# Rescheduling of the adaptive-modulation (w_ada) matmul pairs over the attention items of both layers, with the matching wait thresholds

A Trainium2 kernel in raw Bass, reviewed for correctness before it was run.

## The reference

~~~python
import jax
import jax.numpy as jnp
from jax import lax
import numpy as np
D_MODEL = 1024
BATCH = 1
SEQ = 256
DEPTH = 2
GRID_W = 64
CTX_LEN = 256
MLA_HEADS = 8
MLA_NOPE = 64
MLA_ROPE = 32
MLA_V = 64
MLA_Q_LORA = 256
MLA_KV_LORA = 128
MLA_SCALE = (MLA_NOPE + MLA_ROPE) ** -0.5
NA_HEADS = 4
NA_HEAD_DIM = 64
NA_WIN_R = 8
NA_WIN_C = 16
NA_COL_BLOCK = 16
NA_KEY_COLS = 32
NA_SCALE = NA_HEAD_DIM ** -0.5
FT_GROUPS = 4
FT_GROUP_DIM = 64
N_EXPERTS = 16
N_GROUPS = 4
EXPERTS_PER_GROUP = N_EXPERTS // N_GROUPS
TOP_K = 2
EXPERT_FF = 256
ROPE_THETA = 10000.0
NORM_EPS = 1e-6
Q_BLOCK = 128
NEG_INF = -1e30
N_BRANCH = 3
MLA_WIDTH = MLA_HEADS * MLA_V
NA_WIDTH = NA_HEADS * NA_HEAD_DIM
FT_WIDTH = FT_GROUPS * FT_GROUP_DIM
IN_SPLITS = (MLA_Q_LORA, MLA_KV_LORA, MLA_ROPE, NA_WIDTH, NA_WIDTH, NA_WIDTH, FT_WIDTH)
IN_WIDTH = sum(IN_SPLITS)
kernel_name = 'hybrid_mla_natten_fnet_groupmoe_block'
def rmsnorm(x, g):
    xf = x.astype(jnp.float32)
    y = xf * lax.rsqrt(jnp.mean(xf * xf, axis=-1, keepdims=True) + NORM_EPS)
    return (y * g.astype(jnp.float32)).astype(x.dtype)
def split_cols(a, sizes):
    return jnp.split(a, [int(o) for o in np.cumsum(sizes)[:-1]], axis=-1)
def axial_rope_tables(n_tok):
    n_freq = MLA_ROPE // 4
    inv_freq = ROPE_THETA ** (-jnp.arange(n_freq, dtype=jnp.float32) / n_freq)
    t = jnp.arange(n_tok, dtype=jnp.int32)
    row = (t // GRID_W).astype(jnp.float32)
    col = (t % GRID_W).astype(jnp.float32)
    ang = jnp.concatenate([row[:, None] * inv_freq, col[:, None] * inv_freq], axis=-1)
    return jnp.cos(ang), jnp.sin(ang)
def apply_rope(x, cos, sin):
    xf = x.astype(jnp.float32)
    half = xf.shape[-1] // 2
    x1, x2 = xf[..., :half], xf[..., half:]
    return jnp.concatenate([x1 * cos - x2 * sin, x2 * cos + x1 * sin], axis=-1).astype(x.dtype)
def dense_block_attention(q, k, v, scale):
    b, nq, h, dk = q.shape
    dv = v.shape[-1]
    nb = nq // Q_BLOCK
    qb = q.reshape(b, nb, Q_BLOCK, h, dk).transpose(1, 0, 2, 3, 4)
    def one_block(qblk):
        s = jnp.einsum('bqhd,bkhd->bhqk', qblk, k, preferred_element_type=jnp.float32) * scale
        p = jax.nn.softmax(s, axis=-1).astype(v.dtype)
        return jnp.einsum('bhqk,bkhd->bqhd', p, v)
    o = lax.map(one_block, qb)
    return o.transpose(1, 0, 2, 3, 4).reshape(b, nq, h, dv)
def mla_q(q_lat, q_norm_g, w_q_up, cos, sin):
    b, n, _ = q_lat.shape
    q = (rmsnorm(q_lat, q_norm_g) @ w_q_up).reshape(b, n, MLA_HEADS, MLA_NOPE + MLA_ROPE)
    if cos is None:
        return q
    q_nope, q_pe = q[..., :MLA_NOPE], q[..., MLA_NOPE:]
    return jnp.concatenate([q_nope, apply_rope(q_pe, cos[:, None, :], sin[:, None, :])], axis=-1)
def mla_kv(kv_lat, k_rope, kv_norm_g, w_kv_up, cos, sin):
    b, n, _ = kv_lat.shape
    kv = (rmsnorm(kv_lat, kv_norm_g) @ w_kv_up).reshape(b, n, MLA_HEADS, MLA_NOPE + MLA_V)
    k_nope, v = kv[..., :MLA_NOPE], kv[..., MLA_NOPE:]
    if cos is not None:
        k_rope = apply_rope(k_rope, cos, sin)
    k_pe = jnp.broadcast_to(k_rope[:, :, None, :], (b, n, MLA_HEADS, MLA_ROPE))
    return jnp.concatenate([k_nope, k_pe], axis=-1), v
def neighborhood_attention(q, k, v, k_ctx, v_ctx, rpb):
    b, s, hn, d = q.shape
    rows = s // GRID_W
    wr = min(NA_WIN_R, rows)
    n_cb = GRID_W // NA_COL_BLOCK
    r = jnp.arange(rows)
    row_idx = jnp.clip(r - wr // 2, 0, rows - wr)[:, None] + jnp.arange(wr)
    cb = jnp.arange(n_cb)
    col_idx = jnp.clip(cb * NA_COL_BLOCK - NA_WIN_C // 2, 0, GRID_W - NA_KEY_COLS)[:, None] + jnp.arange(NA_KEY_COLS)
    qcol = cb[:, None] * NA_COL_BLOCK + jnp.arange(NA_COL_BLOCK)
    win_start = jnp.clip(qcol - NA_WIN_C // 2, 0, GRID_W - NA_WIN_C)
    col_mask = (col_idx[:, None, :] >= win_start[..., None]) & (col_idx[:, None, :] < win_start[..., None] + NA_WIN_C)
    kg = k.reshape(b, rows, GRID_W, hn, d)[:, row_idx[:, None, :, None], col_idx[None, :, None, :]]
    vg = v.reshape(b, rows, GRID_W, hn, d)[:, row_idx[:, None, :, None], col_idx[None, :, None, :]]
    qg = q.reshape(b, rows, n_cb, NA_COL_BLOCK, hn, d)
    s_loc = jnp.einsum('brcqhd,brcwkhd->brchqwk', qg, kg, preferred_element_type=jnp.float32) * NA_SCALE
    dr_idx = row_idx - r[:, None] + (NA_WIN_R - 1)
    dc_idx = jnp.clip(col_idx[:, None, :] - qcol[:, :, None], -(NA_WIN_C - 1), NA_WIN_C - 1) + (NA_WIN_C - 1)
    bias = rpb.astype(jnp.float32)[:, dr_idx[:, None, None, :, None], dc_idx[None, :, :, None, :]]
    bias = jnp.transpose(bias, (1, 2, 0, 3, 4, 5))
    s_loc = jnp.where(col_mask[None, None, :, None, :, None, :], s_loc + bias[None], NEG_INF)
    s_loc = s_loc.reshape(b, rows, n_cb, hn, NA_COL_BLOCK, wr * NA_KEY_COLS)
    s_ctx = jnp.einsum('brcqhd,bkhd->brchqk', qg, k_ctx, preferred_element_type=jnp.float32) * NA_SCALE
    p = jax.nn.softmax(jnp.concatenate([s_loc, s_ctx], axis=-1), axis=-1).astype(v.dtype)
    n_loc = wr * NA_KEY_COLS
    p_loc = p[..., :n_loc].reshape(b, rows, n_cb, hn, NA_COL_BLOCK, wr, NA_KEY_COLS)
    p_ctx = p[..., n_loc:]
    o = jnp.einsum('brchqwk,brcwkhd->brcqhd', p_loc, vg) + jnp.einsum('brchqk,bkhd->brcqhd', p_ctx, v_ctx)
    return o.reshape(b, s, hn, d)
def fourier_mix(u):
    b, n, _ = u.shape
    ug = u.reshape(b, n, FT_GROUPS, FT_GROUP_DIM).astype(jnp.float32)
    f = jnp.fft.fft2(ug, axes=(1, 3), norm='ortho').real
    return f.reshape(b, n, FT_WIDTH).astype(u.dtype)
def merge_branches(h, o_a, o_b, o_c, w_gate, b_gate, w_br_mla, w_br_na, w_br_ft, w_out):
    g = jax.nn.sigmoid(h @ w_gate + b_gate)
    g_a, g_b, g_c = jnp.split(g, N_BRANCH, axis=-1)
    m = g_a * (o_a @ w_br_mla) + g_b * (o_b @ w_br_na) + g_c * (o_c @ w_br_ft)
    return m @ w_out
def to_heads(t):
    return t.reshape(t.shape[0], t.shape[1], NA_HEADS, NA_HEAD_DIM)
def token_mixers(h_lat, h_ctx, cos, sin, w_in, q_norm_g, w_q_up, kv_norm_g, w_kv_up, rpb,
                 w_gate, b_gate, w_br_mla, w_br_na, w_br_ft, w_out, need_ctx):
    b, s, _ = h_lat.shape
    pl = split_cols(h_lat @ w_in, IN_SPLITS)
    pc = split_cols(h_ctx @ w_in, IN_SPLITS)
    q_l = mla_q(pl[0], q_norm_g, w_q_up, cos, sin)
    k_l, v_l = mla_kv(pl[1], pl[2], kv_norm_g, w_kv_up, cos, sin)
    k_c, v_c = mla_kv(pc[1], pc[2], kv_norm_g, w_kv_up, None, None)
    o_a = dense_block_attention(q_l, jnp.concatenate([k_l, k_c], axis=1),
                                jnp.concatenate([v_l, v_c], axis=1), MLA_SCALE).reshape(b, s, MLA_WIDTH)
    na_kc, na_vc = to_heads(pc[4]), to_heads(pc[5])
    o_b = neighborhood_attention(to_heads(pl[3]), to_heads(pl[4]), to_heads(pl[5]), na_kc, na_vc, rpb).reshape(b, s, NA_WIDTH)
    o_c = fourier_mix(pl[6])
    y_lat = merge_branches(h_lat, o_a, o_b, o_c, w_gate, b_gate, w_br_mla, w_br_na, w_br_ft, w_out)
    if not need_ctx:
        return y_lat, None
    n_c = h_ctx.shape[1]
    q_c = mla_q(pc[0], q_norm_g, w_q_up, None, None)
    oc_a = dense_block_attention(q_c, k_c, v_c, MLA_SCALE).reshape(b, n_c, MLA_WIDTH)
    oc_b = dense_block_attention(to_heads(pc[3]), na_kc, na_vc, NA_SCALE).reshape(b, n_c, NA_WIDTH)
    oc_c = fourier_mix(pc[6])
    y_ctx = merge_branches(h_ctx, oc_a, oc_b, oc_c, w_gate, b_gate, w_br_mla, w_br_na, w_br_ft, w_out)
    return y_lat, y_ctx
def grouped_moe(h, router_w, router_bias, w_g, w_u, w_d):
    b, n, _ = h.shape
    scores = jax.nn.sigmoid(jnp.einsum('bnd,de->bne', h, router_w, preferred_element_type=jnp.float32))
    sel = scores + router_bias.astype(jnp.float32)
    grp_score = lax.top_k(sel.reshape(b, n, N_GROUPS, EXPERTS_PER_GROUP), TOP_K)[0].sum(-1)
    grp_mask = jax.nn.one_hot(jnp.argmax(grp_score, axis=-1), N_GROUPS, dtype=jnp.bool_)
    exp_mask = jnp.repeat(grp_mask, EXPERTS_PER_GROUP, axis=-1)
    _, top_idx = lax.top_k(jnp.where(exp_mask, sel, -jnp.inf), TOP_K)
    top_w = jnp.take_along_axis(scores, top_idx, axis=-1)
    top_w = top_w / jnp.sum(top_w, axis=-1, keepdims=True)
    gate = jnp.sum(jax.nn.one_hot(top_idx, N_EXPERTS, dtype=jnp.float32) * top_w[..., None], axis=-2)
    hid = jax.nn.silu(jnp.einsum('bnd,edf->bnef', h, w_g)) * jnp.einsum('bnd,edf->bnef', h, w_u)
    hid = hid * gate[..., None].astype(h.dtype)
    return jnp.einsum('bnef,efd->bnd', hid, w_d)
def setup_inputs(seed: int = 0) -> dict:
    key = jax.random.key(seed)
    ks = jax.random.split(key, 32)
    cnt = [0]
    def nrm(shape, scale):
        k = ks[cnt[0]]
        cnt[0] += 1
        return jax.random.normal(k, shape, jnp.float32) * scale
    D = D_MODEL
    L = DEPTH
    return {
        'x': nrm((BATCH, SEQ, D), 1.0),
        'c': nrm((BATCH, D), 1.0),
        'ctx': nrm((BATCH, CTX_LEN, D), 1.0),
        'c_ctx': nrm((D,), 1.0),
        'w_ada': nrm((L, D, 6 * D), 0.5 * D ** -0.5),
        'b_ada': nrm((L, 6 * D), 0.02),
        'norm1_g': 1.0 + nrm((L, D), 0.05),
        'norm2_g': 1.0 + nrm((L, D), 0.05),
        'w_in': nrm((L, D, IN_WIDTH), D ** -0.5),
        'q_norm_g': 1.0 + nrm((L, MLA_Q_LORA), 0.05),
        'w_q_up': nrm((L, MLA_Q_LORA, MLA_HEADS * (MLA_NOPE + MLA_ROPE)), MLA_Q_LORA ** -0.5),
        'kv_norm_g': 1.0 + nrm((L, MLA_KV_LORA), 0.05),
        'w_kv_up': nrm((L, MLA_KV_LORA, MLA_HEADS * (MLA_NOPE + MLA_V)), MLA_KV_LORA ** -0.5),
        'na_rpb': nrm((L, NA_HEADS, 2 * NA_WIN_R - 1, 2 * NA_WIN_C - 1), 0.1),
        'w_gate': nrm((L, D, N_BRANCH * D), D ** -0.5),
        'b_gate': nrm((L, N_BRANCH * D), 0.02),
        'w_br_mla': nrm((L, MLA_WIDTH, D), MLA_WIDTH ** -0.5),
        'w_br_na': nrm((L, NA_WIDTH, D), NA_WIDTH ** -0.5),
        'w_br_ft': nrm((L, FT_WIDTH, D), FT_WIDTH ** -0.5),
        'w_out': nrm((L, D, D), D ** -0.5),
        'router_w': nrm((D, N_EXPERTS), D ** -0.5),
        'router_bias': nrm((N_EXPERTS,), 0.01),
        'w_e_gate': nrm((L, N_EXPERTS, D, EXPERT_FF), D ** -0.5),
        'w_e_up': nrm((L, N_EXPERTS, D, EXPERT_FF), D ** -0.5),
        'w_e_down': nrm((L, N_EXPERTS, EXPERT_FF, D), EXPERT_FF ** -0.5),
        'final_norm_g': 1.0 + nrm((D,), 0.05),
    }
def reference(x, c, ctx, c_ctx, w_ada, b_ada, norm1_g, norm2_g, w_in, q_norm_g, w_q_up, kv_norm_g,
              w_kv_up, na_rpb, w_gate, b_gate, w_br_mla, w_br_na, w_br_ft, w_out, router_w, router_bias,
              w_e_gate, w_e_up, w_e_down, final_norm_g):
    cos, sin = axial_rope_tables(x.shape[1])
    silu_c = jax.nn.silu(c)
    silu_cc = jax.nn.silu(c_ctx)
    x_lat, x_ctx = x, ctx
    for l in range(DEPTH):
        need_ctx = l < DEPTH - 1
        mod = silu_c @ w_ada[l] + b_ada[l]
        mod_c = silu_cc @ w_ada[l] + b_ada[l]
        sh1, sc1, g1, sh2, sc2, g2 = jnp.split(mod[:, None, :], 6, axis=-1)
        csh1, csc1, cg1, csh2, csc2, cg2 = jnp.split(mod_c, 6, axis=-1)
        h_lat = rmsnorm(x_lat, norm1_g[l]) * (1.0 + sc1) + sh1
        h_ctx = rmsnorm(x_ctx, norm1_g[l]) * (1.0 + csc1) + csh1
        y_lat, y_ctx = token_mixers(h_lat, h_ctx, cos, sin, w_in[l], q_norm_g[l], w_q_up[l], kv_norm_g[l],
                                    w_kv_up[l], na_rpb[l], w_gate[l], b_gate[l], w_br_mla[l], w_br_na[l],
                                    w_br_ft[l], w_out[l], need_ctx)
        x_lat = x_lat + g1 * y_lat
        h_lat = rmsnorm(x_lat, norm2_g[l]) * (1.0 + sc2) + sh2
        x_lat = x_lat + g2 * grouped_moe(h_lat, router_w, router_bias, w_e_gate[l], w_e_up[l], w_e_down[l])
        if need_ctx:
            x_ctx = x_ctx + cg1 * y_ctx
            h_ctx = rmsnorm(x_ctx, norm2_g[l]) * (1.0 + csc2) + csh2
            x_ctx = x_ctx + cg2 * grouped_moe(h_ctx, router_w, router_bias, w_e_gate[l], w_e_up[l], w_e_down[l])
    return rmsnorm(x_lat, final_norm_g)
_drawn_inputs = setup_inputs
def setup_inputs(seed=0):
    import zlib
    import numpy as np
    out = dict(_drawn_inputs(seed))
    spreads = {}
    factors = {'q_norm_g': 6.754, 'kv_norm_g': 8.0, 'na_rpb': 8.0, 'b_gate': 5.925}
    for name, (base, spread) in spreads.items():
        noise = np.random.default_rng([zlib.crc32(name.encode()), seed]).standard_normal(out[name].shape)
        drawn = base * np.exp(spread * noise) if base else spread * noise
        out[name] = jnp.asarray(drawn.astype(out[name].dtype))
    for name, factor in factors.items():
        out[name] = (out[name] * factor).astype(out[name].dtype)
    return out
~~~

## The kernel before

This version passed the check below.

Parts that the change does not touch are left out, as marked.

~~~python
from contextlib import ExitStack
import concourse.bass as bass
from concourse import mybir
import numpy as np
F32 = mybir.dt.float32
F32R = mybir.dt.float32r
ALU = mybir.AluOpType
ACT = mybir.ActivationFunctionType
AX = mybir.AxisListType.X
P = 128
D = 1024
KB = D // P
S_LAT = 256
S_CTX = 256
T = S_LAT + S_CTX
DEPTH = 2
GRID_W = 64
HEADS, NOPE, ROPE, VD = 8, 64, 32, 64
Q_LORA, KV_LORA = 256, 128
NA_HEADS, NA_D = 4, 64
WIN_R, WIN_C = 8, 16
FT_G, FT_D = 4, 64
N_EXP, N_GRP = 16, 4
PER_GRP = N_EXP // N_GRP
FF = 256
EPS = 1e-6
NEG = -1e30
MLA_SCALE = (NOPE + ROPE) ** -0.5
NA_SCALE = NA_D ** -0.5
MOD = 6 * KB
CH = 2048
CW = 256
N_ADA = MOD * P // CW
N_IN = 6
N_UP = 2
N_MERGE = D // CW
N_OUT = D // CW
RAW = 5
HALF = CH // 2
N_HI = 4
N_COND = 32
N_MIX = N_IN + N_UP + 4 * N_MERGE + N_OUT
V_BADA, V_N1, V_N2, V_BG, V_QG, V_KVG = 0, 48, 56, 64, 88, 90
V_LAYER = 91
V_C = DEPTH * V_LAYER
V_FN = V_C + 2 * KB
V_RB = V_FN + KB
V_RW = V_RB + N_EXP + 2
V_ALL = V_RW + KB * N_EXP
def build(nc, wts, xin, vecs, rope, dft, biases, out):
    ctx = ExitStack()
    with ctx:
# ... lines 53 to 126 left out
        hx_lo = place("hx_lo", [P, KB, 3 * P], F32R, A0 + 44 * K1)
        perm = place("perm", [P, 4, 7 * P], F32R, A0 + 56 * K1)
        permT = place("permT", [P, 7, T], F32R, A0 + 56 * K1)
        rt = place("rt", [P, 14, 4, N_EXP], F32, R0)
        shw = place("shw", [P, 2, KB, N_EXP], F32, R0)
        pairs6 = place("pairs6", [P, 4, 4, 8], F32, R0 + 2 * 256)
        wins = place("wins", [P, 4, 4, 8], F32, R0 + 4 * 256)
        shift = place("shift", [P, 2, N_EXP], F32, R0 + 14 * 256)
        sh2 = place("sh2", [P, KB, 4], F32R, R0 + 15 * 256)
        sh4 = place("sh4", [4, D], F32R, A0 + 74 * K1)
        sbr = place("sbr", [P, T], F32, A0 + 78 * K1)
        s_act = place("s_act", [P, 2, FF], F32, A0 + 80 * K1)
        hid = place("hid", [P, 2, FF], F32, A0 + 82 * K1)
        diag = place("diag", [P, 4, P], F32, A0 + 82 * K1)
        hdT_hi = place("hdT_hi", [P, 2, FF], F32R, A0 + 84 * K1)
        hdT_lo = place("hdT_lo", [P, 2, FF], F32R, A0 + 86 * K1)
        slots = place("slots", [P, 7 * P], F32, A0 + 88 * K1)
        in_slot = place("in_slot", [4, 7 * P], F32R, A0 + 88 * K1)
        S0 = A0 + 88 * K1 + 3584
        g4 = place("g4", [P, 4, 4], F32, S0)
        g48 = place("g48", [P, 4, 8], F32R, S0 + 64)
        gsl = place("gsl", [P, 7, 4], F32, S0 + 192)
        over = place("over", [P, 4, 3], F32, S0 + 320)
        ahead = place("ahead", [P, 4], F32, S0 + 384)
        past = place("past", [P, 4], F32, S0 + 416)
        over4 = place("over4", [P, 4, 4, 3], F32, A0 + 82 * K1)
        gx9 = place("gx9", [P, 3, 3], F32, S0 + 448)
        slot = place("slot", [P, 4], F32, S0 + 512)
        gxf = place("gxf", [P, 4], F32, A0 + 80 * K1)
        gxi = place("gxi", [P, 4], mybir.dt.int32, S0 + 544)
        assert S0 + 560 <= nc.sbuf_usable_end, (S0, nc.sbuf_usable_end)
        assert A0 + 92 * K1 <= nc.sbuf_usable_end, (A0, nc.sbuf_usable_end)
        o_sp = nc.alloc_sbuf_tensor_at("o_sp", [P, KB, 2, T], F32R, offset=A0)
        bank = [ctx.enter_context(nc.psum_tensor(f"bank{i}", [P, 512], F32)) for i in range(8)]
        def sem(name):
            return ctx.enter_context(nc.semaphore(name))
        full = [sem(f"bank_full{i}") for i in range(8)]
        free = [sem(f"bank_free{i}") for i in range(8)]
        raw_full = [sem(f"raw_full{i}") for i in range(RAW)]
        hi_done = sem("hi_done")
        lo_done = sem("lo_done")
        vec_in = sem("vec_in")
        x_in = [sem(f"x_in{a}") for a in range(4)]
        ada_used = sem("ada_used")
        ada_rows = sem("ada_rows")
        ada_turned = sem("ada_turned")
        ada_mod = sem("ada_mod")
        cst_in = [sem(f"cst_in{l}") for l in range(DEPTH)]
        nab_in = [sem(f"nab_in{l}") for l in range(DEPTH)]
        consts = sem("consts")
        cs_done = sem("cs_done")
        xc_done = sem("xc_done")
        z_done = sem("z_done")
        stream_done = sem("stream_done")
        rs_done = sem("rs_done")
        shw_done = sem("shw_done")
        sh2_done = sem("sh2_done")
        cum_done = sem("cum_done")
        permx_done = sem("permx_done")
        gshi_done = sem("gshi_done")
        gxhi_done = sem("gxhi_done")
        spread_done = sem("spread_done")
        spread_used = sem("spread_used")
        htok_done = sem("htok_done")
        htlo_done = sem("htlo_done")
        x_done = sem("x_done")
        sq_done = sem("sq_done")
        sq_used = sem("sq_used")
        nsq_done = sem("nsq_done")
        acc_done = sem("acc_done")
        sum_done = sem("sum_done")
        ua_done = sem("ua_done")
        uv_done = sem("uv_done")
        hf_done = sem("hf_done")
        hhi_done = sem("hhi_done")
        hlo_done = sem("hlo_done")
        chain = sem("chain")
        lat_done = sem("lat_done")
        latn_done = sem("latn_done")
        lathi_done = sem("lathi_done")
        latlo_done = sem("latlo_done")
        krope_done = sem("krope_done")
        kcopy_done = sem("kcopy_done")
        ohi_done = sem("ohi_done")
        olo_done = sem("olo_done")
        max_done = sem("max_done")
        prob_done = sem("prob_done")
        m_done = sem("m_done")
        mhi_done = sem("mhi_done")
        mlo_done = sem("mlo_done")
        sc_done = sem("sc_done")
        gmask_done = sem("gmask_done")
        slot_done = sem("slot_done")
        perm_done = sem("perm_done")
        g4_done = sem("g4_done")
        diag_done = sem("diag_done")
        gx_done = sem("gx_done")
        slots_in = sem("slots_in")
        silu_done = sem("silu_done")
        hdhi_done = sem("hdhi_done")
        yhi_done = sem("yhi_done")
        permT_done = sem("permT_done")
        w_used = sem("w_used")
        tables = sem("tables")
        pick_done = sem("pick_done")
        moe_end = sem("moe_end")
        y_done = sem("y_done")
        y_out = sem("y_out")
        held = [0] * 8
        turn = [0]
        of_chunk = [[] for _ in range(8)]
        def results(n, banks=None, chunk=False):
            got = []
            for i in range(n):
                b = banks[i] if banks else turn[0] % 8
                if not banks:
                    turn[0] += 1
                got.append((b, held[b]))
                if chunk:
                    of_chunk[b].append(held[b])
                held[b] += 1
            return got
        def nth(b, was):
            return was + 1 - sum(n < was for n in of_chunk[b])
        def items(l):
            got = []
            for h in range(HEADS):
                got.append(("mla", h, 0, 0, T // P))
                if l == 0:
                    got.append(("mla", h, S_LAT, S_LAT, S_CTX // P))
            got.sort(key=lambda it: (it[1] // 2, it[2], it[1]))
            na = []
            for h in range(NA_HEADS):
                na.append(("na", h, 0, 0, T // P))
                if l == 0:
                    na.append(("na", h, S_LAT, S_LAT, S_CTX // P))
            na.sort(key=lambda it: (it[1] // 2, it[2], it[1]))
            return got + na
        norm0 = results(2, chunk=True)
        plan = []
        for l in range(DEPTH):
            s = {"norm1": norm0 if l == 0 else results(2, chunk=True)}
            n_ft = 4 if l == 0 else 2
            s["qlat"], s["kvlat"] = results(2, chunk=True), results(2, chunk=True)
            s["naq"] = results(2, chunk=True)
            s["qss"], s["kvss"] = results(1), results(1)
            s["nak"], s["navu"] = results(2, chunk=True), results(4, chunk=True)
            s["qup"], s["kup"], s["vup"], s["ftp"], s["fto"] = [], [], [], [], []
            for g in range(4):
                s["qup"] += results(1) + results(1, chunk=(g == 3))
                if g < n_ft:
                    s["ftp"] += results(1)
                if 1 <= g <= n_ft:
                    s["fto"] += results(1)
            s["kup"] += results(2)
            if n_ft == 4:
                s["fto"] += results(1)
            s["kup"] += results(1) + results(1, chunk=True)
            s["vup"] += results(3) + results(1, chunk=True)
            its = items(l)
            s["S"] = [results(2, [2 * (i % 2), 2 * (i % 2) + 1]) for i in range(len(its))]
            s["PT"] = [results(nk // 2, [4, 5]) for _, _, _, _, nk in its]
            s["O"] = [results(1, [6])[0] for i in range(len(its) // 2)]
            s["n_ft"], s["ada"] = n_ft, (7, held[7])
            s["items"] = its
            s["issue"] = [[] if i + 2 >= len(its) else [i + 2] if its[i + 2][0] == "mla"
                          else [i + 2, i + 3] if its[i + 2][1] % 2 == 0 else [] for i in range(len(its))]
            s["merge"] = []
            for j in range(N_MERGE):
                gate, lead = results(6, chunk=True), results(2, chunk=True)
                c0, c1 = results(1, chunk=True) + results(1), results(2, chunk=True)
                s["merge"].append({"gate": gate, "br": [[lead[0]] + c0, [lead[1]] + c1]})
            s["shift"] = results(1, [6])[0]
            s["sh4"] = results(2, [6, 6]) if l == 0 else []
            s["norm2"] = results(1, [7], chunk=True)
            s["out"] = [results(1, [2 * (j % 2)]) + results(1, [2 * (j % 2) + 1], chunk=True) for j in range(N_OUT)]
            s["tok"] = [results(1, [4 + kb % 2])[0] for kb in range(KB)]
            nq = T if l == 0 else S_LAT
            n_ext = nq // P - 1
            n_it = 4 * (4 + n_ext)
            s["n_ext"], s["n_it"] = n_ext, n_it
            s["warm"] = results(1, [1], chunk=True)
            s["rank"] = results(1, [0])
            s["ind"] = results(2, [0, 1]) if l == 0 else []
            s["gs"] = [results(1, [2 + kb % 6])[0] for kb in range(KB)]
            s["gsl"], s["row"] = results(1, [3]), results(1, [6])
            s["gu"] = [results(1, [i % 2], chunk=True)[0] for i in range(n_it)]
            s["hdT"] = [results(1, [2 + i % 2])[0] for i in range(n_it)]
            s["Y"] = [results(2, [4, 5], chunk=True) for u in range(4 + n_ext)]
            s["gx"] = [results(1, [6 + i % 2])[0] for i in range(KB)]
            s["back"] = [results(1, [6 + i % 2])[0] for i in range(2 * KB)]
            plan.append(s)
        last_norm = results(2, chunk=True)
        n_early = 4
        pairs = [((0, p), (0, 4 + p)) for p in range(n_early)]
        rest = [(0, c) for c in range(8, N_ADA)] + [(1, c) for c in range(N_ADA)]
        pairs += [(rest[i], rest[i + 1]) for i in range(0, len(rest), 2)]
        ada = [at_ for pair in pairs for at_ in pair]
        groups = [[m] for m in range(n_early)] + [list(range(m, m + 4)) for m in range(n_early, len(pairs), 4)]
        group_of = {m: (gi, r) for gi, g in enumerate(groups) for r, m in enumerate(g)}
        ada_upto = [len(groups), len(groups)]
        pair_at = {(0, i): m for i, m in zip([0, 1, 2, 3, 4, 5, 6, 7, 9, 10, 11, 12, 14, 15, 16, 17, 19, 20, 21, 22],
                                             range(n_early, len(pairs)))}
        group_at = {at_: group_of[m][0] for at_, m in pair_at.items() if m == groups[group_of[m][0]][-1]}
        first = {}
        home = []
        stream = [("ada", 0), ("ada", 1), ("mix", 0), ("ada", 2), ("ada", 3), ("ada", 4), ("ada", 5), ("mix", 1),
                  ("ada", 6), ("ada", 7)]
        ring_slot = [0, 1, 2, 3, 4, 0, 1, 3, 4, 0]
        n_split = 0
        n_dram = DEPTH * N_ADA
        for l in range(DEPTH):
            n_it = plan[l]["n_it"]
            first["in", l] = n_split
            first["moe", l] = n_split + N_MIX
            home += [n_dram + i for i in range(N_MIX)]
            e0 = n_dram + N_MIX
            for i in range(n_it):
                at_ = [e0 + 3 * i + a if i < N_EXP else (l, i // 4 - 4, e0 + 3 * (i % 4) + a) for a in range(3)]
                home += at_[:2]
                if i > 0:
                    home.append(down_at)
                down_at = at_[2]
            home.append(down_at)
            n_end = n_split + N_MIX + 3 * n_it
            stream += [("mix", s) for s in range(n_split + (2 if l == 0 else 0), n_split + N_IN + N_UP)]
            stream += [("ada", 2 * pair_at[l, i] + a) for i in range(len(plan[l]["items"])) if (l, i) in pair_at
                       for a in range(2)]
            stream += [("mix", s) for s in range(n_split + N_IN + N_UP, n_end)]
            n_split = n_end
            n_dram += N_MIX + 3 * N_EXP
        at_ada = {n: p for p, (kind, n) in enumerate(stream) if kind == "ada"}
        at_mix = {n: p for p, (kind, n) in enumerate(stream) if kind == "mix"}
        assert sorted(at_ada) == list(range(len(ada)))
        N_HALF = 2 * n_split
        ring_slot += [(1, 2, 4, 0, 3)[(p - len(ring_slot)) % 5] for p in range(len(ring_slot), len(stream))]
        ring_turn, ring_prev, last_in = [], [], {}
        for p, slot_ in enumerate(ring_slot):
            ring_prev.append(last_in.get(slot_))
            ring_turn.append(ring_slot[:p].count(slot_))
            last_in[slot_] = p
        def raw_wait(p):
            return raw_full[ring_slot[p]], 16 * (ring_turn[p] + 1)
        def acc_from(n):
            return 5 * n + 2 if n else 0
        def group_bank(g):
            return 6 + g % 2 if g < n_early else 7
        def group_rows(g):
            return rows0[:, g % 2, :] if g < n_early else rows[:, g % 2, :]
        def up_chunk(l, i):
            return first["moe", l] + (3 * i - 1 if i else 0)
        def down_chunk(l, i):
            return first["moe", l] + min(3 * i + 4, 3 * plan[l]["n_it"] - 1)
        def step_halves(l, i):
            got = []
            if i < plan[l]["n_it"]:
                got += range(2 * up_chunk(l, i), 2 * up_chunk(l, i) + 4)
            if i > 0:
                got += range(2 * down_chunk(l, i - 1), 2 * down_chunk(l, i - 1) + 2)
            return got
        def back_at(l, i):
            n = (1, 18) if l == 0 else (4, 18)
            return [m for m in range(4) if n[1] + m // n[0] == i]
        block = ctx.enter_context(nc.Block())
        @block.sync
        def _(sp):
            sp.dma_start(vec[:], vecs).then_inc(vec_in, 16)
            def load(p, src):
                if ring_prev[p] is not None:
                    kind, n = stream[ring_prev[p]]
                    if kind == "ada":
                        sp.wait_ge(ada_used, n + 1)
                    else:
                        sp.wait_ge(w_used, 2 * n + 2)
                sp.dma_start(raw[:, ring_slot[p], :], src).then_inc(raw_full[ring_slot[p]], 16)
            for a in range(4):
                sp.dma_start(x[:, 2 * a:2 * a + 2, :], xin[:, 2 * a:2 * a + 2, :]).then_inc(x_in[a], 16)
            groups = {}
            for p, (kind, n) in enumerate(stream):
                if kind == "ada":
                    l, c = ada[n]
                    load(p, wts[l * N_ADA + c])
                elif isinstance(home[n], int):
                    load(p, wts[home[n]])
                else:
                    l, u, c = home[n]
                    if l not in groups:
                        sp.wait_ge(gx_done, l + 1)
                        groups[l] = [sp.value_load(gxi[0:1, e:e + 1], min_val=0, max_val=N_GRP - 1)
                                     for e in range(plan[l]["n_ext"])]
                    load(p, wts[bass.ds(groups[l][u] * 12 + c, 1)].rearrange("o p n -> (o p) n"))
            for a in range(4):
                sp.wait_ge(y_done, 2 * a + 2)
                sp.dma_start(out[:, 2 * a:2 * a + 2, :], x[:, 2 * a:2 * a + 2, 0:S_LAT]).then_inc(y_out, 16)
            sp.wait_ge(y_out, 64)
        @block.gpsimd
        def _(pool):
            nc.gpsimd.memset(ident[:], 0.0).then_inc(consts, 1)
            nc.gpsimd.memset(ones[:], 1.0).then_inc(consts, 1)
            nc.gpsimd.memset(eps[:, 0:1], EPS).then_inc(consts, 1)
            nc.gpsimd.memset(cs[:], 0.0).then_inc(cs_done, 1)
            pool.wait_ge(consts, 3)
            nc.gpsimd.affine_select(out=ident[:], in_=ident[:], compare_op=ALU.not_equal, fill=1.0, base=0,
                                    pattern=[[-1, P]], channel_multiplier=1).then_inc(consts, 1)
            pool.wait_ge(consts, 4)
            nc.gpsimd.affine_select(out=before[:], in_=ones[:], compare_op=ALU.is_gt, fill=0.0, base=0,
                                    pattern=[[1, P]], channel_multiplier=-1).then_inc(tables, 1)
            nc.gpsimd.iota(slot_of[:], pattern=[[P, 8]], base=0, channel_multiplier=1,
                           allow_small_or_imprecise_dtypes=True).then_inc(tables, 1)
            nc.gpsimd.iota(eps[:, 1:4], pattern=[[P, 3]], base=P, channel_multiplier=0,
                           allow_small_or_imprecise_dtypes=True).then_inc(tables, 1)
            nc.gpsimd.affine_select(out=lower_of[:], in_=ones[:, 0:16].rearrange("p (i j) -> p i j", j=4), compare_op=ALU.is_gt,
                                    fill=0.0, base=0, pattern=[[1, 4], [-1, 4]], channel_multiplier=0).then_inc(tables, 1)
            nc.gpsimd.iota(first_of[:], pattern=[[P, 4]], base=0, channel_multiplier=0,
                           allow_small_or_imprecise_dtypes=True).then_inc(tables, 1)
            nc.gpsimd.iota(past_of[:], pattern=[[-P, 4]], base=3 * P, channel_multiplier=0,
                           allow_small_or_imprecise_dtypes=True).then_inc(tables, 1)
            nc.gpsimd.iota(unit_no[:], pattern=[[1, 3], [0, 3]], base=0, channel_multiplier=0,
                           allow_small_or_imprecise_dtypes=True).then_inc(tables, 1)
            pool.wait_ge(tables, 7)
            for l in range(DEPTH):
                if l == 0:
                    pool.wait_ge(hf_done, 4)
                else:
                    pool.wait_ge(moe_end, l)
                pool.dma_start(rp[:], rope).then_inc(cst_in[l], 16)
                pool.dma_start(ft[:], dft[:, 0:1024].rearrange("p (a n) -> p a n", a=2)).then_inc(cst_in[l], 16)
                pool.dma_start(fd[:], dft[:, 1024:1280].rearrange("p (a n) -> p a n", a=2)).then_inc(cst_in[l], 16)
                pool.dma_start(nab[:], biases[l]).then_inc(nab_in[l], 16)
                pool.wait_ge(krope_done, l + 1)
                nc.gpsimd.tensor_copy(k[64:128, 1:HEADS, :], k[64:128, 0:1, :].to_broadcast([64, HEADS - 1, T]))\
                  .then_inc(kcopy_done, 1)
                pool.wait_ge(x_done, 2 * l + 1)
                nc.gpsimd.iota(slots[:], pattern=[[1, 7 * P]], base=0, channel_multiplier=0,
                               allow_small_or_imprecise_dtypes=True).then_inc(slots_in, 1)
        @block.scalar
        def _(act):
            n_sq = [0]
            n_norm = [0]
            def half_high(g):
                c = at_mix[g // 2]
                o = g % 2 * HALF
                act.wait_ge(*raw_wait(c))
                if g >= N_HI:
                    act.wait_ge(w_used, g - N_HI + 1)
                nc.scalar.copy(w_hi[:, g % N_HI, :], raw[:, ring_slot[c], o:o + HALF]).then_inc(hi_done, 1)
            def high(s):
                half_high(2 * s)
                half_high(2 * s + 1)
            def chunk_done(s):
                act.wait_ge(w_used, 2 * s + 2)
            def square(src):
                n = n_sq[0]
                if n >= 2:
                    act.wait_ge(sq_used, n - 1)
                nc.scalar.activation(sq[:, n % 2, 0:src.shape[-1]], src, ACT.Square).then_inc(sq_done, 1)
                n_sq[0] += 1
            def root(res, n, width):
                b, was = res
                act.wait_ge(full[b], nth(b, was))
                ins = nc.scalar.activation(rinv[:, 0:n], bank[b][:, 0:n], ACT.Sqrt, bias=eps[:, 0:1], scale=1.0 / width)
                ins.then_inc(free[b], 1)
                return ins
            def preload(func):
                nc.scalar.activation(junk[:, 0:1], eps[:, 0:1], func)
            def norm_root(res, nt):
                act.wait_ge(sum_done, n_norm[0])
                nc.scalar.activation(rs[:, 0:nt // P], bank[res[0][0]][:, 0:nt // P], ACT.Sqrt, bias=eps[:, 0:1],
                                     scale=1.0 / D).then_inc(free[res[0][0]], 1)
            def block_square(kb, nt):
                if kb >= 2:
                    act.wait_ge(acc_done, acc_from(n_norm[0]) + max(kb - 2, 1))
                nc.scalar.activation(sq[:, kb % 2, 0:nt], x[:, kb, 0:nt], ACT.Square).then_inc(nsq_done, 1)
                if kb == KB - 1:
                    n_norm[0] += 1
            def block_squares(res, blocks, nt):
                for kb, (b, was) in zip(blocks, res):
                    act.wait_ge(free[b], was + 1)
                    block_square(kb, nt)
            def mod_rows(g):
                act.wait_ge(ada_used, 2 * groups[g][-1] + 2)
                if g >= 2:
                    act.wait_ge(ada_turned, g - 1)
                nc.scalar.copy(group_rows(g), bank[group_bank(g)][:]).then_inc(ada_rows, 1)
            def copies(l, nt):
                n0 = l * KB
                for kb in range(KB):
                    if l == 0 and kb % 2 == 0:
                        mod_rows(kb // 2)
                        if kb == 0:
                            half_high(0)
                        if kb == 2:
                            half_high(1)
                        if kb == 4:
                            half_high(2)
                            half_high(3)
                    act.wait_ge(hf_done, n0 + kb + 1)
                    for st in range(nt // S_LAT):
                        c = slice(st * S_LAT, (st + 1) * S_LAT)
                        ins = nc.scalar.activation(h_hi[:, kb, c], tmp[:, kb % 2, c], ACT.Identity,
                                                   bias=mod[:, l, kb, st:st + 1])
                    ins.then_inc(hhi_done, 1)
            def token_block(l, kb, nt):
# ... lines 530 to 545 left out
            for l in range(DEPTH):
                nq = T if l == 0 else S_LAT
                L = plan[l]
# ... lines 549 to 624 left out
                its = L["items"]
                n0 = 0 if l == 0 else len(plan[0]["items"])
                o0 = 4 if l == 0 else 4 + len(plan[0]["items"]) // 2 + 2
                def softmax(i):
                    kind, h, q0, k0, nk = its[i]
# ... lines 630 to 647 left out
                softmax(1)
                for i in range(len(its)):
                    turned(i)
                    if i >= 2 and i % 2 == 0:
                        out_high(i - 1)
                    if i + 2 < len(its):
                        softmax(i + 2)
                    if l == 1 and i in (3, 5):
# ... lines 656 to 658 left out
                if l == 0:
                    half_high(2 * s0 + 16)
                out_high(len(its) - 1)
                if l == 0:
                    half_high(2 * s0 + 17)
# ... lines 664 to 666 left out
                for j in range(N_MERGE):
                    M = L["merge"][j]
# ... lines 669 to 782 left out
        def _(dve):
# ... lines 784 to 814 left out
            def norm(l, nt):
# ... lines 816 to 843 left out
                if l == 0:
# ... lines 845 to 848 left out
                    lower(1)
                    for m in range(1, n_early):
                        half_low(m)
                        scaled(2 * m)
# ... lines 853 to 864 left out
            def modulated(g):
                dve.wait_ge(ada_turned, g + 1)
                b = group_bank(g)
                if g < n_early:
                    for a, (l, c) in enumerate(pairs[g]):
                        o = l * V_LAYER + V_BADA + 2 * c
                        ins = nc.vector.tensor_tensor(mod[:, l, 2 * c:2 * c + 2, :],
# ... lines 872 to 874 left out
                else:
                    n = len(groups[g])
                    l, c = pairs[groups[g][0]][0]
                    o = l * V_LAYER + V_BADA + 2 * c
                    for r in range(n):
# ... lines 880 to 884 left out
            def coefficients(l, which, k0, k1):
                o = l * V_LAYER + V_N1 + 8 * which
                dve.wait_ge(ada_mod, k1 // 2 if (l, which) == (0, 0) else ada_upto[0 if which == 0 else l])
                link(nc.vector.scalar_tensor_tensor(
                    out=coef[:, l, which, k0:k1, :], in0=mod[:, l, 24 * which + 8 + k0:24 * which + 8 + k1, :], scalar=1.0,
# ... lines 890 to 900 left out
            for l in range(DEPTH):
                nq = T if l == 0 else S_LAT
                L = plan[l]
# ... lines 904 to 950 left out
                n_ft = L["n_ft"]
                o0 = 0 if l == 0 else 4 + len(plan[0]["items"]) // 2
                def query(h):
                    b, was = L["qup"][h]
# ... lines 955 to 991 left out
                its = L["items"]
                n0 = 0 if l == 0 else len(plan[0]["items"])
                def maxima(i):
                    kind, h, q0, k0, nk = its[i]
# ... lines 996 to 1024 left out
                normalise(0)
                for i in range(len(its)):
                    if i + 1 < len(its):
                        normalise(i + 1)
                    if (l, i - 1) in group_at:
                        modulated(group_at[l, i - 1])
                    if i + 2 < len(its):
                        maxima(i + 2)
                    if i >= 2 and i % 2 == 0:
# ... lines 1034 to 1036 left out
                if l == 0:
                    half_low(2 * s0 + 16)
                out_low(len(its) - 1)
                if l == 0:
                    half_low(2 * s0 + 17)
                low(s0 + 9)
                dve.wait_ge(ada_mod, ada_upto[l])
                coefficients(l, 1, 0, KB)
                if l == 0:
                    coefficients(1, 0, 0, KB)
                s = s0 + N_IN + N_UP
                for j in range(N_MERGE):
                    M = L["merge"][j]
# ... lines 1050 to 1348 left out
        def _(pe):
# ... lines 1350 to 1411 left out
            def condition_half(m, half):
                g, r = group_of[m]
                if m >= n_early and r == 0:
                    pe.wait_ge(ada_mod, g)
                elif 2 <= m < n_early:
                    pe.wait_ge(ada_mod, m - 1)
                p = at_ada[2 * m + half]
                if m == n_early and half == 0:
                    pe.wait_ge(free[plan[0]["ada"][0]], plan[0]["ada"][1])
                pe.wait_ge(*raw_wait(p))
                o = bank[group_bank(g)][:, half * CW:(half + 1) * CW]
                for a in range(2):
                    for j in range(4):
                        kb = 2 * j + a
                        w = 8 + N_COND * kb - 2 * r
                        ins = nc.tensor.matmul(o[32 * j:32 * j + 32, :], cs[:, w:w + N_COND],
                                               raw[:, ring_slot[p], kb * CW:(kb + 1) * CW], start=(r == 0 and half == 0 and a == 0),
                                               stop=(m == groups[g][-1] and a == 1), skip_group_check=True)
                ins.then_inc(ada_used, 1)
            def condition(m):
                condition_half(m, 0)
                condition_half(m, 1)
            def turn_rows(g):
                pe.wait_ge(ada_rows, g + 1)
                n = 2 * len(groups[g])
                for a in range(4):
                    ins = nc.tensor.matmul(bank[group_bank(g)][:, n * a:n * a + n], group_rows(g)[:, a * P:(a + 1) * P],
# ... lines 1439 to 1450 left out
            for l in range(DEPTH):
                nq = T if l == 0 else S_LAT
                L = plan[l]
# ... lines 1454 to 1469 left out
                if l == 0:
# ... lines 1471 to 1481 left out
                    for kb in range(5, KB):
                        latent(kb)
                    pe.wait_ge(ada_mod, n_early)
                else:
                    for kb in range(KB):
# ... lines 1487 to 1569 left out
                its = L["items"]
                n0 = 0 if l == 0 else len(plan[0]["items"])
                pe.wait_ge(kcopy_done, l + 1)
                def score_block(i, qb):
# ... lines 1574 to 1622 left out
                scores([1])
                for i in range(len(its)):
                    if (l, i - 1) in group_at:
                        turn_rows(group_at[l, i - 1])
                    turn_probs(i)
                    scores(L["issue"][i])
                    if (l, i) in pair_at:
                        condition(pair_at[l, i])
                    if i % 2 == 1:
                        values(i)
                pe.wait_ge(ada_mod, ada_upto[l])
                s = s0 + N_IN + N_UP
                for j in range(N_MERGE):
                    M = L["merge"][j]
# ... lines 1637 to 1931 left out
def _vectors(i):
# ... lines 1933 to 1937 left out
    cols.append(np.tile(i["router_bias"][None], (P, 1)))
# ... lines 1939 to 1972 left out
def kernel(**inputs):
# ... lines 1974 to 1986 left out
    args = [nc.dram_tensor(n, a.shape, F32, kind="ExternalInput").ap() for n, a in arrays.items()]
    out = nc.dram_tensor("out", [P, KB, S_LAT], F32, kind="ExternalOutput").ap()
# ... lines 1989 to 1992 left out
~~~

## The change

The modulation product silu(c) @ w_ada is interleaved with the attention items so that its weight stream hides behind attention. Previously all twenty late pairs ran during layer 0's 24 items. This version leaves sixteen there, more thinly spaced, and moves the last group of four (layer 1's sc2 and g2, which only layer 1's second norm and MoE residual need) into layer 1's items 5, 7, 9 and 10. `ada_upto` becomes `[len(groups) - 1, len(groups)]`, so layer 0 waits only for the groups finished by then.

~~~diff
--- before.py
+++ after.py
@@ -323,11 +323,11 @@
         pairs += [(rest[i], rest[i + 1]) for i in range(0, len(rest), 2)]
         ada = [at_ for pair in pairs for at_ in pair]
         groups = [[m] for m in range(n_early)] + [list(range(m, m + 4)) for m in range(n_early, len(pairs), 4)]
         group_of = {m: (gi, r) for gi, g in enumerate(groups) for r, m in enumerate(g)}
-        ada_upto = [len(groups), len(groups)]
-        pair_at = {(0, i): m for i, m in zip([0, 1, 2, 3, 4, 5, 6, 7, 9, 10, 11, 12, 14, 15, 16, 17, 19, 20, 21, 22],
-                                             range(n_early, len(pairs)))}
+        ada_upto = [len(groups) - 1, len(groups)]
+        pair_at = {at_: m for at_, m in zip([(0, i) for i in (0, 2, 3, 4, 5, 6, 7, 9, 10, 11, 13, 14, 16, 17, 19, 21)]
+                                            + [(1, i) for i in (5, 7, 9, 10)], range(n_early, len(pairs)))}
         group_at = {at_: group_of[m][0] for at_, m in pair_at.items() if m == groups[group_of[m][0]][-1]}
         first = {}
         home = []
         stream = [("ada", 0), ("ada", 1), ("mix", 0), ("ada", 2), ("ada", 3), ("ada", 4), ("ada", 5), ("mix", 1),
~~~

## The check

The check is the build for the chip, then a run in the instruction-level simulator with its race detector on. The run must end, and the outputs must be finite and agree with the reference within bounds. The ways it can end:

A. it passes
B. a data race: two accesses to the same memory (SBUF, PSUM or DRAM) that nothing orders, a PSUM bank conflict among them
C. a semaphore race: a wait that different increments can meet, or an increment or clear that is not ordered with a wait and can change what the wait sees
D. deadlock or hang: instructions wait on each other for ever, whether the build finds the cycle, the simulator stops, or the run times out
E. NaN or inf turns up in an output or on the way
F. wrong values: finite, but they differ from the reference by more than the check allows
G. a read of memory that was never written or still holds another tile's data, or an access out of bounds
H. the build refuses the kernel: no space, an operand or instruction that the hardware rules do not allow, or a check of the builder such as low-precision accumulation
I. the chip stops the program with an error

## The review, before the run

**Counts.** `N_ADA` = 48·128/256 = 24, so there are 24 pairs. Groups 0–3 are single pairs; groups 4–8 hold m = 4–7, 8–11, 12–15, 16–19 and 20–23. Group 8 is layer 1, chunks 16–23 (sc2, g2). `ada_upto` = [8, 9].

**Consumers of `mod` (safe).**
- `coefficients(0, 1)` and `coefficients(1, 0)` wait for `ada_mod` 8. They need groups 5 and 6.
- `coefficients(1, 1)` indexes `ada_upto[l]` = 9 and so covers group 8.
- Layer 1's sh1 and sc1 come from group 6, still in layer 0.

**Turning points (safe).** `group_at` ends groups at (0,4), (0,9), (0,14), (0,21) and (1,10). PE and DVE act at `i - 1`, so at 5, 10, 15, 22 and 11. Layer 1 has 8 + 4 = 12 items, so i = 11 exists. In layer 0, `pe.wait_ge(ada_mod, g)` for m = 8, 12 and 16 falls at or after the preceding group's turn.

**Bank 7 (probably safe).** The explicit `free` wait covers only `m == n_early`. In layer 1 the order against earlier users of bank 7 follows transitively, through the scores and probabilities of items 0–5. Merge reuse is held by `pe.wait_ge(ada_mod, ada_upto[l])`.

**`cs` and `rows` in layer 1 (doubtful).** `cs` must now survive layer 0's MoE; `rows` is written anew by `mod_rows` for each group. The placement of `cs` is not shown; an overlay there would leave another tile's data to be read.

**Raw ring in layer 1 (least trusted).** SP issues loads strictly in `stream` order. For each layer that order is mix s0..s0+7, then the ada chunks from `pair_at`, then mix from s0+8. Layer 1 formerly had no ada chunks there. It now has eight, ada 40–47, ahead of mix s0+8.

The ring has five slots, and the rotation `(1, 2, 4, 0, 3)` repeats every five positions. If ada 40 sits at p0, mix s0+8 sits at p0+8 and reuses the slot of p0+3, which is ada 43. `load` therefore does `sp.wait_ge(ada_used, 44)`. That value comes from the second half of m = 21, which PE runs at item 7. Even the earlier load of ada 45 waits for ada 40, which PE uses at item 5.

**Who needs mix s0+8, and when.** After the item loop, ACT runs `half_high(2 * s0 + 16)` and `half_high(2 * s0 + 17)` only under `if l == 0`; DVE does the same with `half_low`. Layer 1 must convert those halves earlier. ACT's loop has `if l == 1 and i in (3, 5):`, two trips for exactly two halves. The body is hidden, but it can hardly be anything else. This was harmless when the chunk arrived early, and the change leaves it alone.

**The cycle.**
- ACT at i = 3 has issued softmax(5) and then blocks in `act.wait_ge(*raw_wait(c))` for mix s0+8.
- SP cannot issue that load until `ada_used` reaches 44, at PE item 7.
- PE runs `turn_probs(i)` before `condition(pair_at[l, i])`, so item 7 needs the probabilities of items 6 and 7.
- ACT produces softmax(6) at i = 4 and softmax(7) at i = 5, both behind the blocked wait.

PE may stall even sooner, since ACT's `turned(4)` is also behind that wait. A conversion placed before the loop would block in the same way. Layer 0 is unaffected because its conversions follow all its conditions.

The stop comes before PE uses `cs` in layer 1, so a possible overlay there would not show first. No shape, operand or allocation changes, so a build refusal over those is unlikely.

Chances: A 6%, B 2%, C 1%, D 85%, E 1%, F 3%, G 1%, H 1%, I 0%.

Forecast: D

## The result

The version deadlocked.

~~~text
DeadlockException: Deadlock detected!
simulate(): machine quiescent with 12 timeline(s) still parked — deadlock:
  core 0 I-1016: parked on SemWait { wait: SyncWait { sync_type: semaphore, id: 152, ant_name: Some("x_done"), wait_mode: sem_ge_imm, wait_value: Some(3), wait_reg: None }, receive_overhead_ns: 35 }
  core 0 I-11663: parked on SemWait { wait: SyncWait { sync_type: semaphore, id: 112, ant_name: Some("bank_free4"), wait_mode: sem_ge_imm, wait_value: Some(56), wait_reg: None }, receive_overhead_ns: 12 }
  core 0 I-14568: parked on DeviceAcquire { device: Engine { engine: Pool, component: WAIT_STAGE }, role: OTHER, parts: DeviceParts { mask: 65535, mode: 0 } }
  core 0 I-2506: parked on SemWait { wait: SyncWait { sync_type: semaphore, id: 116, ant_name: Some("raw_full0"), wait_mode: sem_ge_imm, wait_value: Some(560), wait_reg: None }, receive_overhead_ns: 4 }
  core 0 I-5166: parked on SemWait { wait: SyncWait { sync_type: semaphore, id: 170, ant_name: Some("ohi_done"), wait_mode: sem_ge_imm, wait_value: Some(20), wait_reg: None }, receive_overhead_ns: 7 }
  core 0 I-5168: parked on DeviceAcquire { device: Engine { engine: DVE, component: WAIT_STAGE }, role: OTHER, parts: DeviceParts { mask: 65535, mode: 0 } }
  core 0 I-5170: parked on DeviceAcquire { device: Engine { engine: DVE, component: WAIT_STAGE }, role: OTHER, parts: DeviceParts { mask: 65535, mode: 0 } }
  core 0 I-5172: parked on DeviceAcquire { device: Engine { engine: DVE, component: WAIT_STAGE }, role: OTHER, parts: DeviceParts { mask: 65535, mode: 0 } }
  core 0 I-5174: parked on DeviceAcquire { device: Engine { engine: DVE, component: WAIT_STAGE }, role: OTHER, parts: DeviceParts { mask: 65535, mode: 0 } }
  core 0 I-5176: parked on DeviceAcquire { device: Engine { engine: DVE, component: WAIT_STAGE }, role: OTHER, parts: DeviceParts { mask: 65535, mode: 0 } }
  core 0 I-5179: parked on DeviceAcquire { device: Engine { engine: DVE, component: WAIT_STAGE }, role: OTHER, parts: DeviceParts { mask: 65535, mode: 0 } }
  core 0 I-722: parked on SemWait { wait: SyncWait { sync_type: semaphore, id: 128, ant_name: Some("ada_used"), wait_mode: sem_ge_imm, wait_value: Some(41), wait_reg: None }, receive_overhead_ns: 0 }
  Core 0: ACT waits for SP, SP waits for PE, PE waits for ACT.
  Core 0: ACT is stuck at I-2506 (EventSemaphore, just before kernel.py:472): raw_full0 (Sem116) is 544 and must be >= 560. SP I-728 (DMACopy, kernel.py:401) would add 16, but comes 3 instructions after I-722, where SP is stuck; 15 more instructions would add to it.
[cut]
~~~

## The repair

A later version passed the same check. Against the failing version:

~~~diff
--- before.py
+++ after.py
@@ -344,28 +344,40 @@
             for i in range(n_it):
                 at_ = [e0 + 3 * i + a if i < N_EXP else (l, i // 4 - 4, e0 + 3 * (i % 4) + a) for a in range(3)]
                 home += at_[:2]
                 if i > 0:
                     home.append(down_at)
                 down_at = at_[2]
             home.append(down_at)
             n_end = n_split + N_MIX + 3 * n_it
             stream += [("mix", s) for s in range(n_split + (2 if l == 0 else 0), n_split + N_IN + N_UP)]
+            late = [("mix", s) for s in range(n_split + N_IN + N_UP, n_end)]
+            if l > 0:
+                kept = len(stream)
+                stream.append(late.pop(0))
             stream += [("ada", 2 * pair_at[l, i] + a) for i in range(len(plan[l]["items"])) if (l, i) in pair_at
                        for a in range(2)]
-            stream += [("mix", s) for s in range(n_split + N_IN + N_UP, n_end)]
+            stream += late
             n_split = n_end
             n_dram += N_MIX + 3 * N_EXP
         at_ada = {n: p for p, (kind, n) in enumerate(stream) if kind == "ada"}
         at_mix = {n: p for p, (kind, n) in enumerate(stream) if kind == "mix"}
         assert sorted(at_ada) == list(range(len(ada)))
         N_HALF = 2 * n_split
-        ring_slot += [(1, 2, 4, 0, 3)[(p - len(ring_slot)) % 5] for p in range(len(ring_slot), len(stream))]
+        ring = (1, 2, 4, 0, 3)
+        step = 0
+        while len(ring_slot) < len(stream):
+            p = len(ring_slot)
+            if p > kept and stream[p][0] == "ada":
+                ring_slot.append(ring[(step + (p - kept - 1) % 4) % 5])
+            else:
+                ring_slot.append(ring[step % 5])
+                step += 1
         ring_turn, ring_prev, last_in = [], [], {}
         for p, slot_ in enumerate(ring_slot):
             ring_prev.append(last_in.get(slot_))
             ring_turn.append(ring_slot[:p].count(slot_))
             last_in[slot_] = p
         def raw_wait(p):
             return raw_full[ring_slot[p]], 16 * (ring_turn[p] + 1)
         def acc_from(n):
             return 5 * n + 2 if n else 0
~~~

## Which parts matter

Each of these was run through the same check:

- only the part of the repair at lines 353 to 355 (from `stream += [("ada", 2 * pair_at[l, i] + a) for i in range(len(plan[l]["`) of the failing version: deadlocked, as before

## Why

**The lines.** The change puts four pairs at `[(1, i) for i in (5, 7, 9, 10)]`. The stream builder, which the change leaves alone, appends a layer's ada chunks before its later mix chunks, and SP loads strictly in that order. Layer 1 now has eight ada chunks (40–47) in front of mix s0+8.

**Positions.** Layer 0 has n_it = 28 and `N_MIX` = 28, so 112 split chunks, and s0 = 112 for layer 1.

- Ten opening entries, mix 2–7, 32 ada chunks and mix 8–111 fill positions 0–151.
- Mix 112–119 take 152–159, ada 40–47 take 160–167, and mix 120 (s0+8) takes 168.
- From position 10 the slots rotate through (1, 2, 4, 0, 3). Position 160 is slot 1, 163 is slot 0, 165 is slot 1 and 168 is slot 0.
- Slot 0 has 3 + 31 = 34 earlier loads, so the wait for mix 120 is 16·35 = 560, with 544 already there. These are the tool's numbers.

**Code order and the ring of waits.**

- **SP:** the load of ada 45 (165) reuses ada 40's slot and waits for `ada_used` 41. Ada 46, ada 47 and mix 120 follow it. The tool likewise puts the missing load three instructions after SP's stuck point.
- **PE:** in each trip `turn_probs(i)` precedes `condition(pair_at[l, i])`. The increment to 41 comes from the first half of m = 20 at item 5, after `turn_probs(5)`. Counting the plan, bank 4 has 51 uses before layer 1's items and each item adds one. `bank_free4` ≥ 56 is therefore item 5 waiting for item 4's result to be evacuated, if PE waits on `free[b]` ≥ `was` as its visible wait on `plan[0]["ada"]` does.
- **ACT:** it is parked at the copy in `half_high`, on mix 120. By that count it has passed `turned(3)` and not reached `turned(4)`, which fits the trip i = 3 of `if l == 1 and i in (3, 5):`. That body and the body of `turned` are left out.

So ACT waits for SP's load of mix 120, which stands behind ada 45. Ada 45 waits for PE's `condition` at item 5. That waits for ACT's evacuation of item 4, which stands behind the blocked copy. The tool states the same cycle. DVE on `ohi_done` and Pool on `x_done` are bystanders outside that cycle.

**The repair.** `stream.append(late.pop(0))` puts mix s0+8 at position 160, ahead of layer 1's ada chunks. SP can then load it without waiting for any of layer 1's `condition` calls.

That alone still deadlocked: the stream part was run by itself. It must include the lines that define `late`, since it ran at all. Its message is not shown, but the arithmetic explains it. Under the old rotation ada 44 falls on position 165, slot 1, which is mix 120's slot. `load` then waits for `w_used` 242. Mix 120 is the first merge chunk, multiplied after the item loop, while PE needs ada 44 inside that loop at item 9.

The ring rewrite removes this second cycle. The ada chunks after `kept` rotate over the other four slots (2, 4, 0, 3), and `step` stands still meanwhile. Ada 44–47 then follow ada 40–43, released at items 5 and 7. Slot 1 is next used at position 173, by mix 125. For positions up to `kept` the new loop gives the old slots.

Both parts are needed, and together they remove the cycles rather than hide them; no wait was weakened. `ada_upto` and the thresholds in `coefficients` have nothing to do with the fault and are unchanged in the passing version. The ring part alone was not run; it would also lack `kept`.

**Not settled:** the exact text at ACT's trips 3 and 5, and where the stream-only variant stopped.

## On a chip

It would hang on a chip too, though that was not run. Per the Trainium skill's "Trainium Architecture — The Big Picture", engines run separate instruction streams that meet only through semaphores, and the code's waits form a closed cycle on them; its "Debugging Trainium Hangs" page lists an unsatisfiable set of semaphore waits as a cause of hangs.

## The review in hindsight

The review was right and named the cause. The deciding step was to treat the weight stream as one ordered queue: it noticed that layer 1's ada chunks now precede mix s0+8, and it set that against `if l == 1 and i in (3, 5):` on ACT, which the change had not moved. Inferring the hidden body from the `if l == 0` guards around `half_high(2 * s0 + 16)` was sound.

Its main chain runs through `ada_used` 44 at item 7, which is later than the point where the machine stopped. SP was stuck already at ada 45 on 41, and PE at item 5. The review states both facts, in "Even the earlier load of ada 45 waits for ada 40" and "ACT's `turned(4)` is also behind that wait", but only as asides. In-order SP makes the earliest blocked load the one to build on.

Its doubt about `cs` and `rows` is closed by the repaired version. That version still uses them in layer 1 and passes without touching their placement.

## What to carry to other kernels

When work moves to a later phase of a kernel with one in-order load stream, list the loads that now stand in front of each chunk the other engines need, and check that none of them waits on work that itself needs that chunk. Compute the ring slot and the previous owner of each moved load: loading the needed chunk first is not enough if a following load falls on its slot and is itself needed before that chunk is consumed. Look also for early conversions in the phase that receives the work, since they may have relied on the old order.
